# A change to a kernel

A Trainium2 kernel in Tile. Each change is traced through the code before it is run; then its result is given, and at the end why.

## The inputs

From the reference program:

~~~python
D_MODEL = 1024
BATCH = 1
SEQ = 256
DEPTH = 1
SB_HEADS = 8
SB_HEAD_DIM = 64
SB_WIDTH = SB_HEADS * SB_HEAD_DIM
SB_BLOCK = 128
GLA_HEADS = 4
GLA_DK = 64
GLA_DV = 128
GLA_KW = GLA_HEADS * GLA_DK
GLA_VW = GLA_HEADS * GLA_DV
GLA_RANK = 16
GLA_TAU = 16.0
GLA_CHUNK = 64
D_FF = 2816
CONV_WIDTH = 3
EPS = 1e-6
IN_SIZES = (SB_WIDTH, SB_WIDTH, SB_WIDTH,
            GLA_KW, GLA_KW, GLA_VW, GLA_VW,
            GLA_RANK,
            D_MODEL, D_MODEL)
IN_TOTAL = sum(IN_SIZES)
D_POOL = D_MODEL // 2
POOL_WINDOWS = (2, 4, 8, 16)
N_POOL_GROUPS = len(POOL_WINDOWS)
POOL_GROUP_DIM = D_POOL // N_POOL_GROUPS
V_HEAD_DIM = 64
N_HEADS = (D_MODEL // 2) // V_HEAD_DIM
D_ATTN = N_HEADS * V_HEAD_DIM
D_MIX = D_POOL + D_ATTN
QK_NOPE_DIM = 64
QK_ROPE_DIM = 32
QK_DIM = QK_NOPE_DIM + QK_ROPE_DIM
Q_LORA_RANK = D_MODEL // 4
KV_LORA_RANK = D_MODEL // 8
ROPE_THETA = 10000.0
Q_BLOCK = 128
D_IN_PROJ = D_POOL + Q_LORA_RANK + KV_LORA_RANK + QK_ROPE_DIM
N_EXPERTS = 32
def setup_inputs(seed=0):
    out = dict(first_inputs(seed))
    for name, value in second_inputs(seed + 1).items():
        if name != "x":
            out[name + "_2"] = value
    return out
def setup_inputs(seed=0):
    import zlib
    import numpy as np
    out = dict(_drawn_inputs(seed))
    spreads = {}
    factors = {'b_gate': 2.955, 'conv_b': 3.005, 'b_gate_up_2': 8.0, 'b_down_2': 8.0, 'b_router_2': 3.091}
    for name, (base, spread) in spreads.items():
        noise = np.random.default_rng([zlib.crc32(name.encode()), seed]).standard_normal(out[name].shape)
        drawn = base * np.exp(spread * noise) if base else spread * noise
        out[name] = __import__('jax').numpy.asarray(drawn.astype(out[name].dtype))
    for name, factor in factors.items():
        out[name] = (out[name] * factor).astype(out[name].dtype)
    return out
~~~

## The kernel

This version passes the check below. Parts that the changes do not touch are left out, as marked.

~~~python
from contextlib import ExitStack
import numpy as np
import concourse.bass as bass
import concourse.tile as tile
from concourse import mybir
F32 = mybir.dt.float32
F32R = mybir.dt.float32r
BF16 = mybir.dt.bfloat16
I32 = mybir.dt.int32
U32 = mybir.dt.uint32
AF = mybir.ActivationFunctionType
OP = mybir.AluOpType
AX = mybir.AxisListType
PSUM = bass.MemoryType.PSUM
PE = mybir.EngineType.PE
P = 128
T = 256
D = 1024
DC = 8
NF = 22
NE = 32
CAP = 64
EPS = 1e-6
NEG = -1.0e30
RING_A = 3
RING_B = 2
RING_C = 5
RING = RING_A + RING_B + RING_C
QSCALE = 96.0 ** -0.5
ALPHA = 1.702
LIMIT = 7.0
VEC = {}
# ... lines 33 to 38 left out
NVEC = _n
CST = {}
# ... lines 41 to 45 left out
NCST = _n
# ... lines 47 to 52 left out
TWO_PI = 6.283185307179586
MAGIC = 12582912.0
PI_LO = 3.1415925
TWO_PI_PARTS = (6.28125, 0.0019350051879882812, 3.0199159795074593e-07)
W_IN_ORDER = (("gqk", 1536), ("gv", 2048), ("sbq", 0), ("sbk", 512), ("sbv", 1024), ("gr", 2560),
# ... lines 58 to 61 left out
    def put(name, v):
        a, b = CST[name]
        c[:, a:b] = v
    put("suf", np.where(i[:, None] >= i[None, :], -1.0, 0.0))
    same = (i[:, None] // 64) == (i[None, :] // 64)
# ... lines 67 to 141 left out
def build(nc, tc, a, out, dump=lambda name, ap: None, upto=99):
    ctx = ExitStack()
    mm = nc.tensor.matmul
    act = nc.scalar.activation
    vtt = nc.vector.tensor_tensor
    vts = nc.vector.tensor_scalar
    stt = nc.vector.scalar_tensor_tensor
    with ctx:
        enter = ctx.enter_context
        enter(tc.manual_schedule(engines={PE, mybir.EngineType.SP}))
        cp = enter(tc.tile_pool(name="cp", bufs=1))
        ring = [enter(tc.tile_pool(name="ra", bufs=RING_A))] * RING_A
        aux = enter(tc.tile_pool(name="aux", bufs=4, space=PSUM))
        front = ExitStack()
        fenter = front.enter_context
        mmp = fenter(tc.tile_pool(name="mm", bufs=4, space=PSUM))
        hl = fenter(tc.tile_pool(name="hl", side="right", bufs=3))
        fc = fenter(tc.tile_pool(name="fc", side="right", bufs=1))
        rs = fenter(tc.tile_pool(name="rs", side="right", bufs=1))
        phase = ExitStack()
        ctx.push(phase)
        def table(name, after=None):
            phase.close()
            with tc.issue_after(after.ins) if after else ExitStack():
                pre = tc.keep_in_program_order(nc.scalar.preload_act_table_set(name))
            phase.enter_context(tc.issue_after(pre.ins if hasattr(pre, "ins") else pre))
        LNEXP = "natural_log_exp_and_others"
        table(LNEXP)
        def load(pool, name, shape, ap, dt=F32, eng=None):
            t = pool.tile(shape, dt, name=name)
            (eng or nc.sync).dma_start(out=t, in_=ap)
            return t
        def ring_tile():
            ring.append(ring.pop(0))
            return ring[-1].tile([P, 4096], F32, name="w")
        def wload(ap, n=4096):
            t = ring_tile()
            nc.sync.dma_start(out=t[:, :n], in_=ap)
            return t
        def eload(i):
            t = ring_tile()
            cuts = (0, 4096) if i < 6 * NE - 4 else (0, 2048, 4096) if i < 6 * NE - 1 else (0, 2048, 3072, 4096)
            for p, q in zip(cuts, cuts[1:]):
                nc.sync.dma_start(out=t[:, p:q], in_=a["wexp"][i // 6, i % 6, :, p:q])
            return t
        def bank(pool, name):
            return pool.tile([P, 512], F32, name=name)
        xs = ExitStack()
        xp = xs.enter_context(tc.tile_pool(name="xp", side="right", bufs=1))
        xT = xp.tile([P, DC, T], F32, name="xT")
# ... lines 192 to 200 left out
        def vec(name, j=0, n=1):
            s = VEC[name][0]
            return vecs[:, s + j:s + j + n]
        def const(name):
            s, e = CST[name]
            return cst[:, s:e]
        def const2(name):
            s, e = CS2[name]
            return cst2[:, s:e]
        ident = const2("ident")
        ones = cp.tile([P, P], F32, name="ones")
        nc.vector.memset(ones, 1.0)
        nones = fc.tile([P, P], F32, name="nones")
        nc.vector.memset(nones, -1.0)
        def rstd(ps, n, name, y=None):
            u = rs.tile([P, T], F32, name="rs_u")
            l = rs.tile([P, T], F32, name="rs_l")
            if y is None:
                y = rs.tile([P, T], F32, name=name)
# ... lines 220 to 227 left out
        def split(src, n, name="", pool=None):
            shape = [P, n]
            hi = (pool or hl).tile(shape, F32R, name=name + "hi")
            lo = (pool or hl).tile(shape, F32R, name=name + "lo")
            act(hi, src, AF.Copy)
            vtt(lo, src, hi[:].bitcast(F32), op=OP.subtract)
            return hi, lo
        def split3(src, k, n):
            hi = hl.tile([P, 1024], F32R, name="hi")
            lo = hl.tile([P, 1024], F32R, name="lo")
            hv = hi[:].rearrange("p (k n) -> p k n", k=k)
            lv = lo[:].rearrange("p (k n) -> p k n", k=k)
            act(hv, src, AF.Copy)
            vtt(lv, src, hv.bitcast(F32), op=OP.subtract)
            return hv, lv
        def unit_b(ps, hv, lv, xh, xl, nk, start=True, stop=True):
            for k in range(nk):
                mm(ps, hv[:, k, :], xh[:, k, :], start=start and k == 0, stop=False, skip_group_check=True)
                mm(ps, hv[:, k, :], xl[:, k, :], start=False, stop=False, skip_group_check=True)
            for k in range(nk):
                mm(ps, lv[:, k, :], xh[:, k, :], start=False, stop=stop and k == nk - 1, skip_group_check=True)
# ... lines 249 to 279 left out
        def run(gen):
            for _ in gen:
                pass
        def fill(gens, n):
            for _ in range(n):
                while gens:
                    try:
                        next(gens[0])
                        break
                    except StopIteration:
                        gens.pop(0)
        def colsum(sq, nk, ps, start=True, stop=True):
            for k in range(nk):
                mm(ps, ones, sq[:, k, :], start=start and k == 0, stop=stop and k == nk - 1, skip_group_check=True)
        sq = xp.tile([P, DC, T], F32, name="sq")
        xh = xp.tile([P, DC, T], F32R, name="xh")
        xl = xp.tile([P, DC, T], F32R, name="xl")
# ... lines 297 to 304 left out
        ap1 = ats.enter_context(tc.tile_pool(name="ap1", side="right", bufs=1))
        tp = ats.enter_context(tc.tile_pool(name="tp", side="right", bufs=2))
# ... lines 307 to 309 left out
        def s2():
            return ap1.tile([P, 512], F32, name="s2", bufs=3)
        wt = {}
        for j, (name, _) in enumerate(W_IN_ORDER):
            wt[name] = (lambda j=j: wload(a["win"][j].rearrange("p k n -> p (k n)")))
        gqk = ap1.tile([P, 4, T], F32, name="gqk")
        gq, gk = gqk[:, 0:2, :], gqk[:, 2:4, :]
        vv = ap1.tile([P, 4, 512], F32, name="vv")
        gv, sbv = vv[:, 0:2, :], vv[:, 2:4, :]
        qk = ap1.tile([P, 8, T], F32, name="qk")
        sbq, sbk = qk[:, 0:4, :], qk[:, 4:8, :]
        gr = ap1.tile([P, 4, T], F32, name="gr")
        gates = ap1.tile([P, 16, T], F32, name="gates")
        r0 = rs.tile([P, T], F32, name="r0")
        rcol = fc.tile([P, 2], F32, name="rcol")
        r0b = r0[:].unsqueeze(1).to_broadcast([P, 2, T])
        def ev_cols(dst, scale=None):
            def f(j, ps):
                o, i = dst[:, 2 * j:2 * j + 2, :], ps[:].rearrange("p (a t) -> p a t", a=2)
                if scale is None:
                    vtt(o, i, r0b, op=OP.mult)
                else:
                    stt(o, i, scale, r0b, op0=OP.mult, op1=OP.mult)
            return f
        def ev_gqk(j, ps):
            ev_cols((gq, gk)[j], (0.125, None)[j])(0, ps)
        def ev_rows(dst):
            def f(tt, ps):
                act(dst[:, tt, :], ps, AF.Copy, scale=rcol[:, tt:tt + 1])
            return f
        def later(f):
            yield from f()
# ... lines 342 to 349 left out
        wgs = tuple(ap1.tile([P, DC, 16], F32R, name=n) for n in ("wgh", "wgl"))
# ... lines 351 to 354 left out
        gaT = ap1.tile([16, T], F32, name="gaT")
        vtt(gaT, gaps[:16, :T], r0[0:16, :], op=OP.mult)
        rps = bank(aux, "aux")
        for tt in range(2):
# ... lines 359 to 373 left out
        for tt in range(2):
# ... lines 375 to 378 left out
        ls = ap1.tile([P, 2, 256], F32, name="ls")
        act(t1, aps, AF.Abs)
        act(t1, t1, AF.Exp, scale=-1.0)
# ... lines 382 to 390 left out
        cums = ap1.tile([P, 2, 4, 64], F32, name="ls")
# ... lines 392 to 394 left out
        qdki = ap1.tile([P, 4, T], F32, name="qdki")
        qd, ki = qdki[:, 0:2, :], qdki[:, 2:4, :]
        ke = ap1.tile([P, 2, T], F32, name="ke")
        fl = lambda t: (t if isinstance(t, bass.AP) else t[:]).rearrange("p k t -> p (k t)")
        dec = ap1.tile([P, 2, 4], F32, name="dec")
        act(e1, cumf, AF.Exp)
        vtt(fl(qd), fl(gq), e1, op=OP.mult)
        e2 = s2()
        act(e2, cumf, AF.Exp, scale=-1.0)
        vtt(fl(ki), fl(gk), e2, op=OP.mult)
# ... lines 405 to 409 left out
        vtt(fl(ke), fl(gk), e3, op=OP.mult)
        fill(fillers, 2)
        gm = ap1.tile([P, 1, 128], I32, name="gm")
        nc.vector.tensor_copy(gm[:, 0, :], const("glamask"))
        attT = ap1.tile([P, 2, 4, 128], F32, name="attT")
        nc.gpsimd.memset(attT, 0.0)
        kps = bank(aux, "aux")
        for tt in range(2):
# ... lines 418 to 428 left out
        ket = ap1.tile([P, 2, 2, 128], F32, name="ls")
# ... lines 430 to 445 left out
        S = ap1.tile([P, 3, 2, 128], F32, name="S")
# ... lines 447 to 452 left out
        og = [bank(aux, "aux") for _ in range(2)]
# ... lines 454 to 465 left out
        og_s = ap1.tile([P, 2, 2, T], F32, name="gqk")
        gsq = ap1.tile([P, 2, 512], F32, name="attT")
# ... lines 468 to 475 left out
        gl = ap1.tile([P, 2, 512], F32, name="qdki")
# ... lines 477 to 479 left out
        act(gl, gl, AF.Exp, scale=-0.5)
        vtt(gl[:].rearrange("p a b -> p (a b)"), gl[:].rearrange("p a b -> p (a b)"),
            og_s[:].rearrange("p a b t -> p (a b t)"), op=OP.mult)
        bmask = ap1.tile([P, 128], BF16, name="bmask")
        nc.vector.tensor_copy(bmask, const("sbmask"))
        bid = fc.tile([P, 128], BF16, name="bid")
        nc.vector.tensor_copy(bid, ident)
        sh = ap1.tile([P, 4, T], F32R, name="sh")
        sl = ap1.tile([P, 4, T], F32R, name="sl")
        fill(fillers, 5)
        def sb_z(h):
# ... lines 491 to 498 left out
            l = tp.tile([P, 512], F32, name="t1")[:, :384]
            sp = tp.tile([P, 512], F32, name="t2")[:, :384]
# ... lines 501 to 505 left out
        def sb_c(z, sp):
            suf = const("suf")
            mm(z[:, 0:256], suf, sp[:, 0:256], start=False, stop=False, skip_group_check=True)
            mm(z[:, 128:256], nones, sp[:, 256:384], start=False, stop=False, skip_group_check=True)
            mm(z[:, 256:384], suf, sp[:, 256:384], start=False, stop=True, skip_group_check=True)
            w = tp.tile([P, 512], F32, name="t3")[:, :384]
            act(w, z[:, :384], AF.Exp)
            return w
        def sb_o(h, w, ops):
            o = ops[(h % 2) * 64:(h % 2) * 64 + 64, 0:256]
            mm(o, sbv[:, 0, h * 64:(h + 1) * 64], w[:, 0:256], start=True, stop=False, skip_group_check=True)
            mm(o[:, 128:256], sbv[:, 1, h * 64:(h + 1) * 64], w[:, 256:384], start=False, stop=True,
               skip_group_check=True)
        def sb():
            for p in range(4):
                zz = [sb_z(2 * p + i) for i in range(2)]
                yield
                ww = [sb_c(*v) for v in zz]
                yield
                o = bank(mmp, "mm")
                for i in range(2):
                    sb_o(2 * p + i, ww[i], o)
                act(sh[:, p, :], o[:, :T], AF.Copy)
                vtt(sl[:, p, :], o[:, :T], sh[:, p, :].bitcast(F32), op=OP.subtract)
                yield
# ... lines 531 to 535 left out
        for i, _ in enumerate(sb()):
# ... lines 537 to 541 left out
        posi = ap1.tile([P, T], I32, name="posi")
        nc.gpsimd.dma_start(out=posi, in_=a["pos"].to_broadcast([P, T]))
        rope = const("rope")
        cs = fc.tile([P, T], F32, name="cs")
# ... lines 546 to 560 left out
        bg2 = fc.tile([P, 16], F32, name="bg2")
        vts(bg2, vec("b_gate", 0, 16), 0.5, None, op0=OP.mult)
        ghl = xp.tile([P, DC, T], F32R, name="sq")
# ... lines 564 to 576 left out
        yh = ap1.tile([P, DC, T], F32R, name="vv")
        yl = ap1.tile([P, DC, T], F32R, name="qk")
        wv = [w[:].rearrange("p (k n) -> p k n", k=4) for w in wb]
        for c2 in range(4):
# ... lines 581 to 588 left out
            ya = tp.tile([P, 512], F32, name="t1")
            yb = tp.tile([P, 512], F32, name="t2")
# ... lines 591 to 597 left out
        fh = xp.tile([P, DC, T], F32R, name="xh")
        flo = xp.tile([P, DC, T], F32R, name="xl")
        fg = xp.tile([P, DC, T], F32, name="sq")
# ... lines 601 to 603 left out
        def ev_out(t0):
            def f(j, ps):
# ... lines 606 to 610 left out
                q = tp.tile([P, 2, T], F32, name="t3")
# ... lines 612 to 621 left out
        def ffn_split(w, i):
            v = w[:].rearrange("p (k n) -> p k n", k=DC)
            return zip(*[split3(v[:, :, (2 * i + s) * 128:(2 * i + s + 1) * 128], DC, 128) for s in range(2)])
# ... lines 625 to 631 left out
        ring.extend([enter(tc.tile_pool(name="rb", side="left", bufs=RING_B))] * RING_B)
        tp = xs.enter_context(tc.tile_pool(name="fp", side="right", bufs=2))
        table("gelu_apprx_tanh_and_others")
        acc = [bank(aux, "aux") for _ in range(4)]
        apad = [tp.tile([P, T + 2], F32, name="apad%d" % i, bufs=1) for i in range(2)]
# ... lines 637 to 639 left out
        def ffn_pair(j, hv, lv):
# ... lines 641 to 645 left out
            g = tp.tile([P, T], F32, name="ffg")
            vtt(g, ps[:, T:2 * T], rf, op=OP.mult)
            b = tp.tile([P, T], F32, name="ffb")
# ... lines 649 to 653 left out
            hi = tp.tile([P, T], F32R, name="ffh", bufs=4)
            lo = tp.tile([P, T], F32R, name="ffl", bufs=4)
# ... lines 656 to 658 left out
        def ffn_out(k, hv, lv, cs=range(8), first=False, last=False):
            hi, lo = actq[k]
            for c in cs:
                o = acc[c // 2][:, (c % 2) * T:(c % 2 + 1) * T]
                w1 = hv[:, c * 128:(c + 1) * 128]
                w2 = lv[:, c * 128:(c + 1) * 128]
                mm(o, w1, hi, start=first and c % 2 == 0, stop=False, skip_group_check=True)
                mm(o, w1, lo, start=False, stop=False, skip_group_check=True)
                mm(o, w2, hi, start=False, stop=last, skip_group_check=True)
# ... lines 668 to 692 left out
        bX = enter(tc.tile_pool(name="bX", side="left", bufs=1))
        bx = ExitStack()
        b2x = bx.enter_context(tc.tile_pool(name="b2x", side="left", bufs=1))
        X = bX.tile([P, DC, T], F32, name="X")
        vh = b2x.tile([P, DC, T], F32R, name="vh")
        vl = b2x.tile([P, DC, T], F32R, name="vl")
        gfa = fc.tile([P, DC], F32, name="gfa")
# ... lines 700 to 708 left out
        for c2 in range(4):
            q = tp.tile([P, 2, 2, T], F32, name="nsq", bufs=2)
# ... lines 711 to 714 left out
            for i in range(2):
                q_ = tp.tile([P, T], F32, name=("ffh", "ffl")[i], bufs=4)
                vtt(q_, q[:, i, 0, :], q[:, i, 1, :], op=OP.add)
                sums.append(q_)
        y12 = b2x.tile([P, 2, T], F32, name="y12")
        r1, r12 = y12[:, 0, :], y12[:, 1, :]
        r12b = r12.unsqueeze(1).to_broadcast([P, 2, T])
        def norms():
# ... lines 723 to 726 left out
            u12 = tp.tile([P, 2, T], F32, name="u12", bufs=1)
            l12 = tp.tile([P, 2, T], F32, name="l12", bufs=1)
# ... lines 729 to 741 left out
        def ev_qkv(j, ps):
            if j == 0:
                vtt(qkv["qkl"][:, 0:2, :], ps[:].rearrange("p (a t) -> p a t", a=2), r12b, op=OP.mult)
            else:
                vtt(qkv["qkl"][:, 2, :], ps[:, 0:T], r12, op=OP.mult)
                vtt(qkv["kr"], ps[0:64, T:2 * T], r12[0:64, :], op=OP.mult)
# ... lines 748 to 751 left out
        b2 = front.enter_context(tc.tile_pool(name="b2", side="right", bufs=1))
# ... lines 753 to 759 left out
        wexp = [eload(i) for i in range(RING_A + RING_B - 2)]
        qkl = qkv["qkl"] = b2.tile([P, 3, T], F32, name="qkl")
        kr = qkv["kr"] = b2.tile([64, T], F32, name="kr")
        run(head)
        upad = b2.tile([P, 4, T + 16], F32, name="pa")
        nc.gpsimd.memset(upad[:, :, 0:16], 0.0)
        def ev_u(j, ps):
            vtt(upad[:, 2 * j:2 * j + 2, 16:], ps[:].rearrange("p (a t) -> p a t", a=2), r12b, op=OP.mult)
        ufill = [tile_b(w2s[1], DC, vh, vl, ev_u)]
        fill(ufill, 2)
        q2 = b2.tile([P, 3, T], F32, name="diff")
# ... lines 771 to 774 left out
        ra = b2.tile([P, 2, T], F32, name="pt", bufs=2)
        rb = b2.tile([P, 2, T], F32, name="pt", bufs=2)
# ... lines 777 to 779 left out
        act(rb, rb, AF.Exp, scale=-0.5)
# ... lines 781 to 790 left out
        ps = bank(mmp, "mm")
        mm(ps[64:128, 0:T], const("ksel")[0:64, :], kr, start=True, stop=True)
        krd = b2.tile([P, T], F32, name="krd")
        nc.vector.tensor_copy(krd[64:128, :], ps[64:128, 0:T])
        fill(ufill, 9)
        q4 = b2x.tile([P, 8, T], F32, name="vh")
        k4 = b2x.tile([P, 8, T], F32, name="vl")
        for i in range(2):
            nc.vector.tensor_copy(k4[64:128, 4 * i:4 * i + 4, :], krd[64:128, :].unsqueeze(1).to_broadcast([64, 4, T]))
        V = b2.tile([P, 2, 512], F32, name="V")
# ... lines 801 to 818 left out
        for tt in range(2):
# ... lines 820 to 822 left out
        sA = b2.tile([P, 4, T + 16], F32, name="pb")
        sB = b2.tile([P, 4, T + 16], F32, name="pc")
        W = T + 16
# ... lines 826 to 830 left out
        tmp = b2.tile([P, 4, 16], F32, name="ptmp")
        diff = b2.tile([P, 4, T], F32, name="diff")
        yp = b2.tile([P, 4, T], F32, name="pc")
# ... lines 834 to 839 left out
        q3 = b2.tile([P, 4, T], F32, name="pb")
        mh = b2.tile([P, DC, T], F32R, name="wq")
        ml = b2.tile([P, DC, T], F32R, name="ml")
# ... lines 843 to 864 left out
        bmla = b2.tile([P, 128], BF16, name="bmla")
        nc.vector.tensor_copy(bmla, const("mlamask"))
        def mla_s(h):
# ... lines 868 to 872 left out
            mx = b2.tile([P, 2], F32, name="mx", bufs=3)
# ... lines 874 to 876 left out
            pr = b2.tile([P, 384], F32, name="pr", bufs=3)
            sm = b2.tile([P, 2], F32, name="sm", bufs=3)
# ... lines 879 to 884 left out
        def mla_t(pr):
            ps = bank(mmp, "mm")
            for i in range(3):
                nc.tensor.transpose(ps[:, i * 128:(i + 1) * 128], pr[:, i * 128:(i + 1) * 128], ident)
            pt = b2.tile([P, 384], F32, name="pt", bufs=2)
            nc.scalar.copy(pt, ps[:, 0:384])
            return pt
        def mla_o(p, pts):
            ops = bank(mmp, "mm")
            for st_ in range(2):
                for i in range(2):
                    h = 2 * p + i
                    o = ops[i * 64:i * 64 + 64, 128 * st_:256]
                    mm(o, V[:, st_, h * 64:(h + 1) * 64], pts[i][:, 256 * st_:256 + 128 * st_], start=st_ == 0,
                       stop=st_ == 1, skip_group_check=True)
            act(q3[:, p, :], ops[:, 0:T], AF.Square)
            act(mh[:, 4 + p, :], ops[:, 0:T], AF.Copy, scale=vec("out_attn", p))
            stt(ml[:, 4 + p, :], ops[:, 0:T], vec("out_attn", p), mh[:, 4 + p, :].bitcast(F32),
                op0=OP.mult, op1=OP.subtract)
# ... lines 904 to 918 left out
        def out_part(half, ys, first):
            for k in range(4):
                kc = 4 * half + k
                hi, lo = split(wo2[half][:, k * 1024:(k + 1) * 1024], 1024)
                for tt in range(2):
                    s_ = slice(tt * 128, (tt + 1) * 128)
                    for nh in range(2):
                        n_ = slice(nh * 512, (nh + 1) * 512)
                        for part in range(3):
                            mm(ys[tt][nh], (mh, ml, mh)[part][:, kc, s_], (hi, hi, lo)[part][:, n_],
                               start=first and k == 0 and part == 0, stop=k == 3 and part == 2, skip_group_check=True)
                    yield
        def residual():
            for tt in range(2):
                for c in range(DC):
                    mm(yb[tt][c // 4][:, (c % 4) * 128:(c % 4 + 1) * 128], X[:, c, tt * 128:(tt + 1) * 128], ident,
                       start=c % 4 == 0, stop=False, skip_group_check=True)
                yield
        pm_ = pool_mix()
        hd = heads()
        res = residual()
        outp = [out_part(0, yb, False)]
        next(pm_)
        for step, _ in enumerate(hd):
# ... lines 943 to 947 left out
            if prs_done[0] and len(wexp) < RING_A + RING_B + 1:
                bx.close()
                ring[:0] = [enter(tc.tile_pool(name="rc", side="left", bufs=1))]
# ... lines 951 to 955 left out
        x2m = bX.tile([P, 2, D], F32, name="X")
        x2 = x2m
        for tt in range(2):
# ... lines 959 to 962 left out
        for _ in range(3):
            next(op1)
        sta = bank(mmp, "mm")
        for tt in range(2):
# ... lines 967 to 969 left out
        rt_ = b2.tile([P, 2], F32, name="rt_")
        vts(rt_, sta[:, 0:2], 1.0 / 512, EPS, op0=OP.mult, op1=OP.add)
        act(rt_, rt_, AF.Ln)
        act(rt_, rt_, AF.Exp, scale=-0.5)
        for tt in range(2):
            for nh in range(2):
                n_ = slice(nh * 512, (nh + 1) * 512)
                stt(x2m[:, tt, n_], ya[tt][nh], rt_[:, tt:tt + 1], x2[:, tt, n_], op0=OP.mult, op1=OP.add)
        dump("x2", x2m)
        front.close()
        ring[:0] = [enter(tc.tile_pool(name="rd", side="left", bufs=RING_C - 1))] * (RING_C - 1)
        mo = enter(tc.tile_pool(name="mo", side="right", bufs=1))
        rt = ExitStack()
        rp = rt.enter_context(tc.tile_pool(name="rp", side="right", bufs=1))
        pm = rt.enter_context(tc.tile_pool(name="pm", bufs=4, space=PSUM))
        bgu = load(mo, "bgu", [P, 512], a["bgu"])
        bdn = load(mo, "bdn", [NE, D], a["bdn"])
        while len(wexp) < RING:
            wexp.append(eload(len(wexp)))
        def token_rstd(name, src, junk):
            ss = mo.tile([P, 2, 2], F32, name="ss")
            for tt in range(2):
                for nh in range(2):
                    act(junk, src(tt, nh), AF.Square, accum_out=ss[:, tt, nh:nh + 1])
            u = mo.tile([P, 2], F32, name="tr_u")
            l = mo.tile([P, 2], F32, name="tr_l")
            r = mo.tile([P, 2], F32, name=name)
            vtt(u, ss[:, :, 0], ss[:, :, 1], op=OP.add)
            vts(u, u, 1.0 / D, EPS, op0=OP.mult, op1=OP.add)
            act(l, u, AF.Ln)
            act(r, l, AF.Exp, scale=-0.5)
            vtt(l, r, r, op=OP.mult)
            vtt(l, l, u, op=OP.mult)
            vts(l, l, -0.5, 1.5, op0=OP.mult, op1=OP.add)
            vtt(r, r, l, op=OP.mult)
            return r
        hT = rp.tile([P, 2, DC, 128], F32, name="hT")
        lps = bank(pm, "pm")
        for tt in range(2):
# ... lines 1009 to 1015 left out
        for tt in range(2):
# ... lines 1017 to 1019 left out
        for tt in range(2):
            for nh in range(2):
                mm(y[tt][nh], ident, x2m[:, tt, nh * 512:(nh + 1) * 512], start=True, stop=False, skip_group_check=True)
        rm = token_rstd("rm", lambda tt, nh: x2m[:, tt, nh * 512:(nh + 1) * 512],
                        rp.tile([P, 512], F32, name="junk"))
        lg = rp.tile([P, 2, NE], F32, name="lg")
        for tt in range(2):
            stt(lg[:, tt, :], lps[:, tt * NE:(tt + 1) * NE], rm[:, tt:tt + 1], br, op0=OP.mult, op1=OP.add)
        dump("lg", lg)
        mx = rp.tile([P, 2, 8], F32, name="rmx")
        ix = rp.tile([P, 2, 8], U32, name="rix")
        ixf = rp.tile([P, 2, 4], F32, name="rixf")
        g4 = rp.tile([P, 2, 4], F32, name="g4")
        gs = rp.tile([P, 2], F32, name="gs")
        for tt in range(2):
# ... lines 1035 to 1041 left out
        oh = rp.tile([P, 8, NE], F32, name="roh")
        og = rp.tile([P, 8, NE], F32, name="rog")
        flat8 = lambda t: t[:].rearrange("p a b -> p (a b)").unsqueeze(2).to_broadcast([P, 8, NE])
        vtt(oh, const2("iota32").unsqueeze(1).to_broadcast([P, 8, NE]), flat8(ixf), op=OP.is_equal)
        vtt(og, oh, flat8(g4), op=OP.mult)
        M = rp.tile([P, 2, NE], F32, name="M")
        G = mo.tile([P, 2, NE], F32, name="G")
        nc.vector.tensor_reduce(M, oh[:].rearrange("p (t k) e -> p t e k", t=2), axis=AX.X, op=OP.add)
        nc.vector.tensor_reduce(G, og[:].rearrange("p (t k) e -> p t e k", t=2), axis=AX.X, op=OP.add)
        ps = bank(pm, "pm")
        uex = const2("uex")
        mm(ps[:, 0:32], uex, M[:, 0, :], start=True, stop=True)
        mm(ps[:, 32:64], ones, M[:, 0, :], start=True, stop=False)
        mm(ps[:, 32:64], uex, M[:, 1, :], start=False, stop=True)
        mm(ps[:, 64:96], ones, M[:, 0, :], start=True, stop=False)
        mm(ps[:, 64:96], ones, M[:, 1, :], start=False, stop=True)
        pos = mo.tile([P, 2, NE], F32, name="pos1")
        stt(pos[:].rearrange("p a e -> p (a e)"), ps[:, 0:64], 1.0, M[:].rearrange("p a e -> p (a e)"),
            op0=OP.add, op1=OP.mult)
        cf = mo.tile([1, 3, NE], F32, name="cf")
        over = mo.tile([1, 6], F32, name="over")
        word = mo.tile([1, 6], I32, name="word")
        for b in range(3):
            stt(cf[:, b, :], ps[0:1, 64:96], float((b + 1) * CAP), const2("pow2")[0:1, :], op0=OP.is_gt, op1=OP.mult)
        nc.vector.tensor_reduce(over, cf[:].rearrange("p b (h e) -> p (b h) e", h=2), axis=AX.X, op=OP.add)
        nc.vector.tensor_copy(word, over)
        rt.close()
        wk = enter(tc.tile_pool(name="wk", side="right", bufs=1))
        wi = enter(tc.tile_pool(name="wi", side="right", bufs=1))
        pgu = enter(tc.tile_pool(name="pgu", bufs=1, space=PSUM))
        pg = enter(tc.tile_pool(name="pg", bufs=2, space=PSUM))
        iota = const2("iota")
        stash = [wi.tile([P, 512], F32, name="um%d" % i) for i in range(3)]
        for t in stash:
            nc.gpsimd.memset(t, 0.0)
        for nh in range(2):
            nc.sync.dma_start(out=stash[nh][0:1, :], in_=a["gfin"][:, nh * 512:(nh + 1) * 512])
        def onehots(es, scale, name, block=0):
            t = wk.tile([P, 2, len(es) * CAP], F32, name=name)
            for i, e in enumerate(es):
                for tt in range(2):
                    nc.gpsimd.tensor_scalar(t[:, tt, i * CAP:(i + 1) * CAP], iota[:, block * CAP:(block + 1) * CAP],
                                            pos[:, tt, e:e + 1], scale(e, tt), op0=OP.is_equal, op1=OP.mult)
            return t
        def rcol(e, tt):
            return rm[:, tt:tt + 1]
        def gcol(e, tt):
            return G[:, tt, e:e + 1]
        def gather(xg, oh, n, part):
            per = 512 // n
            ps = bank(pg, "tr")
            for j in range(per):
                for tt in range(2):
                    c = part * per + j
                    mm(ps[:, j * n:(j + 1) * n], x2m[:, tt, c * 128:(c + 1) * 128], oh[:, tt, :], start=tt == 0,
                       stop=tt == 1)
            cs_ = slice(part * per, (part + 1) * per)
            vtt(xg[:, cs_, :], ps[:].rearrange("p (a b) -> p a b", a=per),
                gf2[:, cs_].unsqueeze(2).to_broadcast([P, per, n]), op=OP.mult)
        def scatter(og, ot):
            ops = bank(pg, "tr")
            for tt in range(2):
                nc.tensor.transpose(ops[:, tt * 128:(tt + 1) * 128], og[:, tt, :], ident)
            nc.scalar.copy(ot, ops[:, 0:T])
        def hidden(e, xg, wg, wu, um):
            gu = [bank(pgu, "g"), bank(pgu, "u")]
            for i, ws in enumerate((wg, wu)):
                for hf in range(2):
                    q = 32 * (2 * i + hf)
                    mm(gu[i][hf * 64:hf * 64 + 64, :], ident[q:q + 32, q + e:q + e + 1].to_broadcast([32, CAP]),
                       bgu[q:q + 32, :], start=True, stop=False, skip_group_check=True)
                for k in range(DC):
                    for hf in range(2):
                        mm(gu[i][hf * 64:hf * 64 + 64, :], xg[:, k, :],
                           ws[k // 4][:, (k % 4) * D + hf * 512:(k % 4) * D + (hf + 1) * 512],
                           start=False, stop=k == DC - 1, skip_group_check=True)
                t = wk.tile([P, 512], F32, name="sg")
                if i == 0:
                    vts(um, gu[0], LIMIT, None, op0=OP.min)
                    act(t, um, AF.Sigmoid, scale=ALPHA)
                    vtt(um, um, t, op=OP.mult)
                else:
                    vts(t, gu[1], LIMIT, -LIMIT, op0=OP.min, op1=OP.max)
                    stt(um, t, 1.0, um, op0=OP.add, op1=OP.mult)
        def turn(um, at=None):
            ps = bank(pg, "tr")
            for j in range(4):
                nc.tensor.transpose(ps[:, j * 128:(j + 1) * 128], um[:, j * 128:(j + 1) * 128], ident)
            if at is None:
                at = wk.tile([P, 4, 2, CAP], F32, name="sg")
            nc.scalar.copy(at[:], ps[:].rearrange("p (a b c) -> p a b c", a=4, b=2))
            return at
        def down(at, wd):
            ps = bank(pg, "tr")
            for k in range(DC):
                for dh in range(2):
                    mm(ps[dh * 64:dh * 64 + 64, :], at[:, k % 4, k // 4, :],
                       wd[k // 4][:, (k % 4) * D + dh * 512:(k % 4) * D + (dh + 1) * 512],
                       start=k == 0, stop=k == DC - 1, skip_group_check=True)
            return ps
        def down_half(at, wdh):
            ps = bank(pg, "tr")
            for k in range(DC):
                r_ = slice((k % 2) * 64, (k % 2) * 64 + 64)
                mm(ps[r_, :], at[:, k % 4, k // 4, :], wdh[:, k * 512:(k + 1) * 512], start=k < 2, stop=k >= DC - 2,
                   skip_group_check=True)
            return ps
        def over_if(e, block):
            w = words[2 * (block - 1) + e // 16]
            return tc.If(((w >> (e % 16)) & 1) > 0, preferred_fallthrough_block=False)
        def over_hidden(e, wg, wu, oh, block=1, check=True):
            with over_if(e, block) if check else ExitStack():
                oh_ = onehots([e], rcol, "ohy", block) if oh is None else oh
                xg_ = wi.tile([P, DC, CAP], F32, name="xgx")
                gather(xg_, oh_, CAP, 0)
                hidden(e, xg_, wg, wu, stash[block - 1])
                if block < 3:
                    over_hidden(e, wg, wu, None, block + 1)
        def over_down(e, wd, block=1, check=True):
            with over_if(e, block) if check else ExitStack():
                ot_ = wi.tile([P, T], F32, name="otx")
                scatter(onehots([e, e], gcol, "og", block), ot_)
                st_ = stash[block - 1]
                at_ = turn(st_)
                for dh, ps in enumerate(down_half(at_, w) for w in wd) if e == NE - 1 else ((None, down(at_, wd)),):
                    nc.scalar.copy(st_, ps)
                    for tt in range(2):
                        for d_ in range(2) if dh is None else (dh,):
                            r_ = slice(d_ * 64, d_ * 64 + 64) if dh is None else slice(0, 128)
                            mm(y[tt][d_], ot_[r_, tt * 128:(tt + 1) * 128], st_[r_, :], start=False, stop=False,
                               skip_group_check=True)
                if block < 3:
                    over_down(e, wd, block + 1)
        def pair_onehots(e):
            return onehots([e, e + 1], rcol, "oh"), onehots([e, e + 1], gcol, "og")
        def combine(ot, ds, tt, rows=slice(0, 128), halves=(0, 1)):
            for dh in halves:
                mm(y[tt][dh], ot[rows, tt * 128:(tt + 1) * 128], ds[rows, dh * 512:(dh + 1) * 512], start=False,
                   stop=False, skip_group_check=True)
        def xg_tile():
            return wk.tile([P, DC, 2 * CAP], F32, name="xg")
        def ot_tile():
            return wk.tile([P, T], F32, name="ot", bufs=2)
        oh, og = pair_onehots(0)
        xg = xg_tile()
        for part in range(2):
            gather(xg, oh, 2 * CAP, part)
        ot = ot_tile()
        scatter(og, ot)
        gt = wi.tile([P, T], F32, name="otx")
        ps = bank(pg, "tr")
        for tt in range(2):
            nc.tensor.transpose(ps[0:NE, tt * 128:(tt + 1) * 128], G[:, tt, :], ident)
        nc.scalar.copy(gt[0:NE, :], ps[0:NE, 0:T])
        words = None
        pend = None
        for e in range(NE):
            while len(wexp) < 6 * e + 6:
                wexp.append(eload(len(wexp)))
            wg, wu, wd = (wexp[6 * e + 2 * i:6 * e + 2 * i + 2] for i in range(3))
            odd = e % 2
            um = wk.tile([P, 512], F32, name="um")
            if e > 0:
                ohx = onehots([e], rcol, "ohx", 1)
            hidden(e, xg[:, :, odd * CAP:(odd + 1) * CAP], wg, wu, um)
            if e == 0:
                for tt in range(2):
                    for nh in range(2):
                        mm(y[tt][nh], gt[0:NE, tt * 128:(tt + 1) * 128], bdn[:, nh * 512:(nh + 1) * 512], start=False, stop=False,
                           skip_group_check=True)
                gfin = mo.tile([P, D], F32, name="bdn")
                for nh in range(2):
                    ps = bank(pg, "tr")
                    mm(ps, ones[0:1, :], stash[nh][0:1, :], start=True, stop=True)
                    nc.scalar.copy(gfin[:, nh * 512:(nh + 1) * 512], ps)
                _, words = nc.values_load_multi_w_load_instructions(word, min_val=0, max_val=65535)
            if e == NE - 1:
                with over_if(e, 1):
                    over_hidden(e, wg, wu, ohx, check=False)
                    over_down(e, wd, check=False)
            elif e > 0:
                over_hidden(e, wg, wu, ohx)
            while len(wexp) < min(6 * e + 4 + RING, 6 * NE):
                wexp.append(eload(len(wexp)))
            if e == 0:
                at = turn(um)
            elif not odd:
                combine(*pend, 0)
                at = turn(um)
                combine(*pend, 1)
            elif e + 1 < NE:
                oh, og = pair_onehots(e + 1)
                xg = xg_tile()
                gather(xg, oh, 2 * CAP, 0)
                at = turn(um)
                gather(xg, oh, 2 * CAP, 1)
                ot_next = ot_tile()
                scatter(og, ot_next)
            else:
                combine(ot, ds, 0, slice(0, 64))
                at = turn(um, wk.tile([P, 4, 2, 2 * CAP], F32, name="xg")[:, :, :, 0:CAP])
                combine(ot, ds, 1, slice(0, 64))
                ot_last = ot_tile()
                scatter(onehots([e, e], gcol, "og"), ot_last)
            if not odd:
                ds = wk.tile([P, D], F32, name="ds")
            if e < NE - 1:
                ps = down(at, wd)
                for dh in range(2):
                    nc.scalar.copy(ds[odd * 64:odd * 64 + 64, dh * 512:(dh + 1) * 512], ps[dh * 64:dh * 64 + 64, :])
            if 0 < e < NE - 1:
                over_down(e, wd)
            if e == NE - 2:
                with over_if(0, 1):
                    w = [eload(i) for i in range(4)]
                    over_hidden(0, w[0:2], w[2:4], None, check=False)
                    for i in range(2):
                        nc.sync.dma_start(out=w[i], in_=a["wexp"][0, 4 + i])
                    over_down(0, w[0:2], check=False)
            while len(wexp) < min(6 * e + 6 + RING, 6 * NE):
                wexp.append(eload(len(wexp)))
            if odd and e + 1 < NE:
                pend = (ot, ds)
                ot = ot_next
        ds = wk.tile([P, D], F32, name="ds")
        ss = mo.tile([P, 2, 2], F32, name="ss")
        junk = wk.tile([P, 512], F32, name="sg")
        res = [[stash[0], stash[2]], [stash[1], wk.tile([P, 512], F32, name="um")]]
        table(LNEXP, nc.scalar.copy(ds[:, 0:512], down_half(at, wd[0])))
        ps = down_half(at, wd[1])
        nc.scalar.copy(ds[:, 512:768], ps[:, 0:256])
        nc.vector.tensor_copy(ds[:, 768:1024], ps[:, 256:512])
        for tt in range(2):
            combine(ot_last, ds, tt, halves=(0,))
            act(junk, y[tt][0], AF.Square, accum_out=ss[:, tt, 0:1])
            vtt(res[tt][0], y[tt][0], gfin[:, 0:512], op=OP.mult)
        for tt in range(2):
            combine(ot_last, ds, tt, halves=(1,))
        u, b, r, l = (mo.tile([P, 2], F32, name=n) for n in ("fin_u", "fin_b", "fin_r", "fin_l"))
        vts(b, ss[:, :, 0], 1.0 / D, EPS, op0=OP.mult, op1=OP.add)
        for tt in range(2):
# ... lines 1283 to 1291 left out
        for tt in range(2):
# ... lines 1293 to 1296 left out
def kernel(**inputs):
    import concourse.bacc as _bacc
    from concourse.bass_utils import run_bass_kernel_spmd as _run
    nc = _bacc.Bacc("TRN2", target_bir_lowering=False, num_devices=1)
    arrays = layout(inputs)
    a = {k: nc.dram_tensor("in_" + k, v.shape, mybir.dt.from_np(v.dtype), kind="ExternalInput").ap()
         for k, v in arrays.items()}
    out = nc.dram_tensor("out_0", (1, T, D), F32, kind="ExternalOutput").ap()
    with tile.TileContext(nc) as tc:
        build(nc, tc, a, out)
    r = _run(nc, [{"in_" + k: v for k, v in arrays.items()}], core_ids=[0])
    return r.results[0]["out_0"]
~~~

## The check

Each version is built for the chip and then run in the instruction-level simulator with its race detector on. The run must end, and the outputs must be finite and agree with the reference within bounds. A version can fail by a data race, a semaphore race, a deadlock, NaN or inf, wrong values, a read of memory that it has not written, or a refusal by the build. The simulator fills memory that was never written with NaN and refuses most reads of bytes that still belong to an earlier tile. Tile gives a tile its slot at its first write; tiles of one tag take their slots in the order in which the code first writes them, while other ready work may be reordered; a deadlock over slots is found when the kernel is built. The race detector takes semaphore waits and drains, with what follows from them, as order. Queue order serves between TensorE's matmuls and transposes, except in the row-tile case below; on another engine it does not order a compute instruction's write after an earlier compute instruction's read, whatever the distance. It also counts as data races, when nothing orders them, two engines on one PSUM bank and 32-partition quadrant, reads included; two matmuls from different row tiles of one tiling mode into one bank and quadrant; and two Pool instructions in which different Q7 cores both read or both write the same 16 partitions, the cores being counted from each operand's start partition. A wait on an engine's compute instruction covers its earlier compute instructions. Most reads of SBUF or PSUM bytes last written under another tensor's name are refused, padding included.

## Change 1, to the kernel above

~~~diff
--- before.py
+++ after.py
@@ -24,7 +24,7 @@
 NEG = -1.0e30
 RING_A = 3
 RING_B = 2
-RING_C = 5
+RING_C = 6
 RING = RING_A + RING_B + RING_C
 QSCALE = 96.0 ** -0.5
 ALPHA = 1.702
@@ -167,9 +167,9 @@
             phase.enter_context(tc.issue_after(pre.ins if hasattr(pre, "ins") else pre))
         LNEXP = "natural_log_exp_and_others"
         table(LNEXP)
-        def load(pool, name, shape, ap, dt=F32, eng=None):
-            t = pool.tile(shape, dt, name=name)
-            (eng or nc.sync).dma_start(out=t, in_=ap)
+        def load(pool, name, shape, ap, rows=P):
+            t = pool.tile(shape, F32, name=name)
+            nc.sync.dma_start(out=t if rows == P else t[0:rows, :], in_=ap)
             return t
         def ring_tile():
             ring.append(ring.pop(0))
@@ -983,7 +983,6 @@
         rp = rt.enter_context(tc.tile_pool(name="rp", side="right", bufs=1))
         pm = rt.enter_context(tc.tile_pool(name="pm", bufs=4, space=PSUM))
         bgu = load(mo, "bgu", [P, 512], a["bgu"])
-        bdn = load(mo, "bdn", [NE, D], a["bdn"])
         while len(wexp) < RING:
             wexp.append(eload(len(wexp)))
         def token_rstd(name, src, junk):
@@ -1059,25 +1058,21 @@
         stt(pos[:].rearrange("p a e -> p (a e)"), ps[:, 0:64], 1.0, M[:].rearrange("p a e -> p (a e)"),
             op0=OP.add, op1=OP.mult)
         cf = mo.tile([1, 3, NE], F32, name="cf")
-        over = mo.tile([1, 6], F32, name="over")
-        word = mo.tile([1, 6], I32, name="word")
+        over = mo.tile([1, 7], F32, name="over")
+        word = mo.tile([1, 7], I32, name="word")
         for b in range(3):
             stt(cf[:, b, :], ps[0:1, 64:96], float((b + 1) * CAP), const2("pow2")[0:1, :], op0=OP.is_gt, op1=OP.mult)
-        nc.vector.tensor_reduce(over, cf[:].rearrange("p b (h e) -> p (b h) e", h=2), axis=AX.X, op=OP.add)
+        nc.vector.tensor_reduce(over[:, 0:6], cf[:].rearrange("p b (h e) -> p (b h) e", h=2), axis=AX.X, op=OP.add)
+        vtt(over[:, 6:7], over[:, 0:1], over[:, 1:2], op=OP.add)
         nc.vector.tensor_copy(word, over)
         rt.close()
         wk = enter(tc.tile_pool(name="wk", side="right", bufs=1))
-        wi = enter(tc.tile_pool(name="wi", side="right", bufs=1))
         pgu = enter(tc.tile_pool(name="pgu", bufs=1, space=PSUM))
         pg = enter(tc.tile_pool(name="pg", bufs=2, space=PSUM))
         iota = const2("iota")
-        stash = [wi.tile([P, 512], F32, name="um%d" % i) for i in range(3)]
-        for t in stash:
-            nc.gpsimd.memset(t, 0.0)
-        for nh in range(2):
-            nc.sync.dma_start(out=stash[nh][0:1, :], in_=a["gfin"][:, nh * 512:(nh + 1) * 512])
-        def onehots(es, scale, name, block=0):
-            t = wk.tile([P, 2, len(es) * CAP], F32, name=name)
+        def onehots(es, scale, name, block=0, t=None):
+            if t is None:
+                t = wk.tile([P, 2, len(es) * CAP], F32, name=name)
             for i, e in enumerate(es):
                 for tt in range(2):
                     nc.gpsimd.tensor_scalar(t[:, tt, i * CAP:(i + 1) * CAP], iota[:, block * CAP:(block + 1) * CAP],
@@ -1149,28 +1144,27 @@
         def over_if(e, block):
             w = words[2 * (block - 1) + e // 16]
             return tc.If(((w >> (e % 16)) & 1) > 0, preferred_fallthrough_block=False)
-        def over_hidden(e, wg, wu, oh, block=1, check=True):
-            with over_if(e, block) if check else ExitStack():
-                oh_ = onehots([e], rcol, "ohy", block) if oh is None else oh
-                xg_ = wi.tile([P, DC, CAP], F32, name="xgx")
-                gather(xg_, oh_, CAP, 0)
-                hidden(e, xg_, wg, wu, stash[block - 1])
-                if block < 3:
-                    over_hidden(e, wg, wu, None, block + 1)
-        def over_down(e, wd, block=1, check=True):
-            with over_if(e, block) if check else ExitStack():
-                ot_ = wi.tile([P, T], F32, name="otx")
-                scatter(onehots([e, e], gcol, "og", block), ot_)
-                st_ = stash[block - 1]
-                at_ = turn(st_)
-                for dh, ps in enumerate(down_half(at_, w) for w in wd) if e == NE - 1 else ((None, down(at_, wd)),):
-                    nc.scalar.copy(st_, ps)
-                    for tt in range(2):
-                        for d_ in range(2) if dh is None else (dh,):
-                            r_ = slice(d_ * 64, d_ * 64 + 64) if dh is None else slice(0, 128)
-                            mm(y[tt][d_], ot_[r_, tt * 128:(tt + 1) * 128], st_[r_, :], start=False, stop=False,
-                               skip_group_check=True)
-                if block < 3:
+        def over_hidden(e, w, block=1):
+            onehots([e], rcol, "", block, oh_x)
+            gather(xg_x, oh_x, CAP, 0)
+            hidden(e, xg_x, w[0:2], w[2:4], stash[block - 1])
+            if block < 3:
+                with over_if(e, block + 1):
+                    over_hidden(e, w, block + 1)
+        def over_down(e, wd, block=1):
+            onehots([e, e], gcol, "", block, og_x)
+            scatter(og_x, ot_x)
+            st_ = stash[block - 1]
+            at_ = turn(st_)
+            for dh, ps in enumerate(down_half(at_, w) for w in wd) if e == NE - 1 else ((None, down(at_, wd)),):
+                nc.scalar.copy(st_, ps)
+                for tt in range(2):
+                    for d_ in range(2) if dh is None else (dh,):
+                        r_ = slice(d_ * 64, d_ * 64 + 64) if dh is None else slice(0, 128)
+                        mm(y[tt][d_], ot_x[r_, tt * 128:(tt + 1) * 128], st_[r_, :], start=False, stop=False,
+                           skip_group_check=True)
+            if block < 3:
+                with over_if(e, block + 1):
                     over_down(e, wd, block + 1)
         def pair_onehots(e):
             return onehots([e, e + 1], rcol, "oh"), onehots([e, e + 1], gcol, "og")
@@ -1182,18 +1176,18 @@
             return wk.tile([P, DC, 2 * CAP], F32, name="xg")
         def ot_tile():
             return wk.tile([P, T], F32, name="ot", bufs=2)
+        bdn = load(wk, "ds", [P, D], a["bdn"], rows=NE)
+        gt = ot_tile()
         oh, og = pair_onehots(0)
         xg = xg_tile()
         for part in range(2):
             gather(xg, oh, 2 * CAP, part)
         ot = ot_tile()
         scatter(og, ot)
-        gt = wi.tile([P, T], F32, name="otx")
         ps = bank(pg, "tr")
         for tt in range(2):
             nc.tensor.transpose(ps[0:NE, tt * 128:(tt + 1) * 128], G[:, tt, :], ident)
         nc.scalar.copy(gt[0:NE, :], ps[0:NE, 0:T])
-        words = None
         pend = None
         for e in range(NE):
             while len(wexp) < 6 * e + 6:
@@ -1201,26 +1195,17 @@
             wg, wu, wd = (wexp[6 * e + 2 * i:6 * e + 2 * i + 2] for i in range(3))
             odd = e % 2
             um = wk.tile([P, 512], F32, name="um")
-            if e > 0:
-                ohx = onehots([e], rcol, "ohx", 1)
+            if e == NE - 1:
+                for nh in range(2):
+                    ps = bank(pg, "tr")
+                    mm(ps, ones[0:1, :], gfin[0:1, nh * 512:(nh + 1) * 512], start=True, stop=True)
+                    nc.scalar.copy(gfin[:, nh * 512:(nh + 1) * 512], ps)
             hidden(e, xg[:, :, odd * CAP:(odd + 1) * CAP], wg, wu, um)
             if e == 0:
                 for tt in range(2):
                     for nh in range(2):
-                        mm(y[tt][nh], gt[0:NE, tt * 128:(tt + 1) * 128], bdn[:, nh * 512:(nh + 1) * 512], start=False, stop=False,
+                        mm(y[tt][nh], gt[0:NE, tt * 128:(tt + 1) * 128], bdn[0:NE, nh * 512:(nh + 1) * 512], start=False, stop=False,
                            skip_group_check=True)
-                gfin = mo.tile([P, D], F32, name="bdn")
-                for nh in range(2):
-                    ps = bank(pg, "tr")
-                    mm(ps, ones[0:1, :], stash[nh][0:1, :], start=True, stop=True)
-                    nc.scalar.copy(gfin[:, nh * 512:(nh + 1) * 512], ps)
-                _, words = nc.values_load_multi_w_load_instructions(word, min_val=0, max_val=65535)
-            if e == NE - 1:
-                with over_if(e, 1):
-                    over_hidden(e, wg, wu, ohx, check=False)
-                    over_down(e, wd, check=False)
-            elif e > 0:
-                over_hidden(e, wg, wu, ohx)
             while len(wexp) < min(6 * e + 4 + RING, 6 * NE):
                 wexp.append(eload(len(wexp)))
             if e == 0:
@@ -1249,15 +1234,28 @@
                 ps = down(at, wd)
                 for dh in range(2):
                     nc.scalar.copy(ds[odd * 64:odd * 64 + 64, dh * 512:(dh + 1) * 512], ps[dh * 64:dh * 64 + 64, :])
-            if 0 < e < NE - 1:
-                over_down(e, wd)
             if e == NE - 2:
-                with over_if(0, 1):
-                    w = [eload(i) for i in range(4)]
-                    over_hidden(0, w[0:2], w[2:4], None, check=False)
-                    for i in range(2):
-                        nc.sync.dma_start(out=w[i], in_=a["wexp"][0, 4 + i])
-                    over_down(0, w[0:2], check=False)
+                spare = ring_tile()
+                stash = [spare[:, i * 512:(i + 1) * 512] for i in range(4)]
+                gfin = spare[:, 2048:3072]
+                xg_x = spare[:, 3072:3584].rearrange("p (k n) -> p k n", k=DC)
+                oh_x = spare[:, 3584:3712].rearrange("p (a n) -> p a n", a=2)
+                og_x = spare[:, 3712:3968].rearrange("p (a n) -> p a n", a=2)
+                ot_x = stash[3][:, 0:T]
+                nc.sync.dma_start(out=gfin[0:1, :], in_=a["gfin"])
+                _, any_ = nc.values_load_multi_w_load_instructions(word[:, 6:7], min_val=0, max_val=131070)
+                with tc.If(any_[0] > 0, preferred_fallthrough_block=False):
+                    _, words = nc.values_load_multi_w_load_instructions(word[:, 0:6], min_val=0, max_val=65535)
+                    nc.gpsimd.memset(spare[:, 0:2048], 0.0)
+                    wx = [ring_tile() for _ in range(4)]
+                    for x in range(NE):
+                        with over_if(x, 1):
+                            for i in range(4):
+                                nc.sync.dma_start(out=wx[i], in_=a["wexp"][x, i])
+                            over_hidden(x, wx)
+                            for i in range(2):
+                                nc.sync.dma_start(out=wx[i], in_=a["wexp"][x, 4 + i])
+                            over_down(x, wx[0:2])
             while len(wexp) < min(6 * e + 6 + RING, 6 * NE):
                 wexp.append(eload(len(wexp)))
             if odd and e + 1 < NE:
@@ -1266,7 +1264,7 @@
         ds = wk.tile([P, D], F32, name="ds")
         ss = mo.tile([P, 2, 2], F32, name="ss")
         junk = wk.tile([P, 512], F32, name="sg")
-        res = [[stash[0], stash[2]], [stash[1], wk.tile([P, 512], F32, name="um")]]
+        res = [stash[0:2], stash[2:4]]
         table(LNEXP, nc.scalar.copy(ds[:, 0:512], down_half(at, wd[0])))
         ps = down_half(at, wd[1])
         nc.scalar.copy(ds[:, 512:768], ps[:, 0:256])
~~~

### Trace

1. Hunks in order.
 - `RING_C` 5 to 6: RING 10 to 11, pool `rd` 4 to 5 slots of 16 KiB.
 - `load`: loses `dt` and `eng`, gains `rows`.
 - `bdn` leaves `mo`; it is later loaded into tag `ds` of `wk`, rows 0-31.
 - `over` and `word` grow to 7 columns; column 6 is the sum of columns 0 and 1.
 - Pool `wi`, the three stash tiles, their memset and the early `gfin` DMAs go. `onehots` can write into a given view.
 - `over_hidden` and `over_down` use views `oh_x`, `xg_x`, `og_x`, `ot_x`; tests for block 1 move to the caller.
 - `gt` moves from `otx` to tag `ot` (2 slots).
 - At e = 31 `gfin` is broadcast through PSUM tag `tr`; the per-expert overflow Ifs go.
 - At e = 30 a ring tile `spare` is carved up; all overflow work for 32 experts runs under one If with four ring tiles `wx`.
 - `res` becomes slices of the stash list.

2. Ring count. At e = 30 the middle loop loads to `min(6*30+4+11, 192)` = 192, so load 191 is issued before `spare`. The end of e = 29 stops at 174+6+11 = 191, so only one load, 191, is made there; its place is that of load 180, half of `wg` for e = 30, read by `hidden(30)` earlier. `spare` then takes the place of 181 and `wx` those of 182 to 185. These are the rest of `wg`, `wu`, and `wd`; `down(at, wd)` is printed above the new block. Live for e = 31 are 186 to 191: 6 + 5 = 11 places, exactly RING. The last `while` loop adds nothing, so no later ring tile waits for these. With 10 places there would have been one short, which explains the constant.

3. Start of the ring. Loads grow to `RING_A + RING_B + 1` = 6 before `rd`; then five `rd` entries go to the front and the list fills to 11. The first rd places take 6 to 10, if 6 is reached in the left-out lines. The later rotation returns to the oldest ones.

4. Layout of `spare` in columns: stash 0-2047, `gfin` 2048-3071, `xg_x` 3072-3583 (8 x 64), `oh_x` 3584-3711 (2 x 64), `og_x` 3712-3967 (2 x 128). All end below 4096. `ot_x` lies in stash[3], columns 1536-1791; the blocks use stash[0..2] only, so they do not collide.

5. Are any bytes of `spare` read unwritten? `gfin[0:1, :]` is filled by the DMA outside the If, and the slot is claimed there. At e = 31 the matmul reads row 0 only, for nh = 0 columns 0-511, and the copy fills all rows of those columns; nh = 1 reads 512-1023, untouched by the first copy. In the If, `onehots` writes all of `oh_x`, `gather` with n = 64, per = 8 writes all of `xg_x`, and `hidden` writes all of the stash before `turn` reads it. If the outer If is not taken, the stash stays unwritten, but `vtt(res[tt][0], ...)` writes before use; the use of `res[tt][1]` is left out. No unwritten read in the printed lines.

6. Flags. `p (b h)` puts block 1, halves 0 and 1, in columns 0 and 1; their sum is at most 131070, the bound given. A second-block overflow implies a first-block one, so one test on column 6 covers all. `tensor_copy(word, over)` covers seven written columns. `words` is set before `over_if` is called.

7. Overflow weights. For x, `wx[0..3]` take parts 0-3 and after the hidden blocks `wx[0], wx[1]` take parts 4 and 5. For x = 31 `down_half` reads the same parts in the same form as the normal tail. Sums into `y` have start=False, so moving them later changes only the rounding order. Expert 0 is included in the loop, and no expert is counted twice because the per-expert calls went.

8. `wx` slots. The first write of `wx` lies inside the nested If of x = 0. Question: if x = 0 is skipped and x = 5 runs, does its DMA still wait for the matmuls that read 182 to 185? The code asks for nothing; the waits are Tile's, which tracks release and conditional blocks. Every nested If rewrites whole tiles before reading them, so contents do not depend on x = 0. How Tile carries a wait across a skipped sibling is not visible in these lines, so this remains a residual risk rather than a finding.

9. Tag `ot`. `gt` is created first but `ot` is written first; two slots hold both. At e = 1 `ot_next` needs a slot: `gt` was last read by the bias matmuls at e = 0, while `ot` is held until the combine at e = 2. Tile allocates from free slots, so `gt`'s slot serves.

10. Tag `ds`. The `bdn` DMA writes rows 0-31, read as `bdn[0:NE, ...]` and `gt[0:NE, ...]`, at e = 0 before `down(0)`. The e = 0 `ds` is first written after that. `ds` at e = 30 has rows 0-63 and is read with `slice(0, 64)`; the If does not touch the tag. On SP the `bdn` DMA may wait for the closed `rp` area; that routing work needs no later printed SP load, so no cycle.

11. Row tiles. `over_down` writes `y[tt][1]` from rows 64-127, and at e = 31 `combine(ot, ds, 0, slice(0, 64))` writes the same bank from rows 0-63. Do these count as concurrent row tiles? Between them stand `hidden(31)`'s 128-row matmuls, which use the whole array and are not another tile of that mode; whether they order the pair is not settled here. Within `over_down` the two row tiles go to different banks. The Trainium skill says matmuls start and complete in program order, and reserves the warning for different row tiles into one bank.

12. PSUM and engines. aux 4 + pgu 2 + pg 2 = 8 banks, unchanged. Pool touches only SBUF: memset and one-hots. The K = 1 matmul at e = 31 uses a fresh `tr` bank, evacuated by ScalarE. Operands start at partition 0.

13. Space. Freed: 4096 + 9216 (`wi`) + 1024 (`ohx`, `ohy`) = 14336 bytes; added 16384; net 2048. Printed: ring 180224, `X` 8192, `bgu` 2048, `wk` 1024+1024+4096+2048+2048+2048+4096 = 16384, sum 206848 of about 212992. That leaves about 6,000 bytes for small `mo` tiles (about 1.2 KiB), `wr` and `br` in `bX`, and `cp`. `ones` plus ident, uex, iota, iota32 and pow2 come to about 2.8 KiB. The full size of `cp` is left out, so the total cannot be formed; nothing printed exceeds the limit.

14. `load`'s removed arguments: both printed calls fit the new signature; other calls are in left-out lines.

15. Weighing: no printed line yields a fault. The riskiest new access is the DMA into `wx` inside sibling Ifs; the places are dead by step 2 because `down(at, wd)` precedes it, and Tile's release tracking supplies the wait. Second is space. The forecast is a pass, with a data race or a build refusal as the main alternatives.

Verdict before the run: it passes the check (chance of passing: 66 in 100).

### Result

The version passed the check.

## Why change 1 passed

A near version deadlocked:

~~~text
DeadlockException: Deadlock detected!
Tile w_8739 (needed by I-8675, BassTileConditionalBlock from kernel.py::1247) is waiting for a slot of tag 'w' (without tag= or offset=, a tile's tag is its name) of pool 'rd' (bufs=4); all of that tag's slots are held by w_8503, w_8505, w_8569, w_8572.
If the tiles on a line above must be live at the same time, raise bufs= for their tag or give some of them another tag.
  line 1303, in kernel: with tile.TileContext(nc) as tc:
~~~

From that version to this one:

~~~diff
--- before.py
+++ after.py
@@ -25,5 +25,5 @@
 RING_A = 3
 RING_B = 2
-RING_C = 5
+RING_C = 6
 RING = RING_A + RING_B + RING_C
 QSCALE = 96.0 ** -0.5
~~~

The change holds five ring tiles at e = 30, `spare` and four `wx`, while expert 31's six weight tiles, loads 186 to 191, are still unread: its `hidden` and `down_half` come later in the code. Six and five make eleven live places, and `RING_C = 6` gives RING = 3 + 2 + 6 = 11. With eleven, `spare` falls on the place of load 181 and `wx` on 182 to 185. Those are expert 30's tiles, last read by `hidden` and by `ps = down(at, wd)` above the block.

The near version differs only in `RING_C = 5`. Its ten places put `spare` on 182 and `wx` on 183 to 186. Load 186 is half of `wg` for expert 31, read only after the outer If, while that If cannot start without the slot. The message fits: a `BassTileConditionalBlock` needs a `w` tile of pool `rd` (bufs=4) with every slot held. That the waiting tile is the last `wx`, and its holders expert 31's weights, is likely; the message gives no load index.

The rule, from the message: tiles live at the same time each need a slot of their tag. That cycle is found while building, so nothing of it reaches a chip.

The trace in hindsight. The forecast was right. Step 2 decided it: 6 + 5 = 11 places, and "With 10 places there would have been one short", which the near version's deadlock confirms. One step is false: step 11 says `hidden(31)`'s matmuls "use the whole array". Each writes `gu[i][hf * 64:hf * 64 + 64, :]`, 64 output partitions, so the weight matmuls use 128 rows by 64 columns, and the bias matmuls, which read `bgu[q:q + 32, :]`, only 32 rows. The pass shows no race was reported there. Step 8 left the `wx` slots inside sibling Ifs open; the pass settles that for the build, and the message shows a slot need charged to a conditional block. Whether the simulated inputs entered the overflow branches is not printed. Steps 3, 5 and 13 rest partly on left-out lines.

To carry over. When a change takes extra tiles from a rotating ring inside a conditional block, count the tiles still to be read after the block plus the new ones against the ring's places. Check which old load each new tile replaces and that its last read stands before the block.
